# A change to a kernel

A Trainium2 kernel in raw Bass for eight cores. Each change is traced through the code before it is run; then its result is given, and at the end why.

## The inputs

From the reference program:

~~~python
D_MODEL = 1024
BATCH = 1
SEQ = 4096
DEPTH = 1
GRID_W = 64
CTX_LEN = 256
D_MIX = D_MODEL
D_A = D_MIX // 2
D_B = D_MIX - D_A
CHUNK = 128
SGU_GROUPS = 4
SGU_CH = D_A // SGU_GROUPS
NA_HEAD_DIM = 64
NA_HEADS = D_B // NA_HEAD_DIM
WIN_R = 8
WIN_C = 16
D_IN = 3 * D_A + 4 * D_B
BRANCH_WIDTHS = (D_A, D_A, D_A, D_B, D_B, D_B, D_B)
SPLIT_POINTS = tuple(int(s) for s in np.cumsum(BRANCH_WIDTHS)[:-1])
KV_START = 3 * D_A + D_B
KV_END = 3 * D_A + 3 * D_B
EPS = 1e-6
NEG_INF = -1e30
kernel_name = "hybrid_sgu_natten_prefix_block"
_drawn_inputs = setup_inputs
def setup_inputs(seed: int = 0) -> dict:
    key = jax.random.key(seed)
    ks = jax.random.split(key, 16)
    f32 = jnp.float32
    nrm = lambda k, shape: jax.random.normal(k, shape, dtype=f32)
    return {
        "x": nrm(ks[0], (BATCH, SEQ, D_MODEL)),
        "c": nrm(ks[1], (BATCH, D_MODEL)),
        "ctx": nrm(ks[2], (BATCH, CTX_LEN, D_MODEL)),
        "c_ctx": nrm(ks[3], (D_MODEL,)),
        "w_ada": nrm(ks[4], (DEPTH, D_MODEL, 3 * D_MODEL)) * (0.5 * D_MODEL ** -0.5),
        "b_ada": nrm(ks[5], (DEPTH, 3 * D_MODEL)) * 0.02,
        "norm_g": 1.0 + 0.02 * nrm(ks[6], (DEPTH, D_MODEL)),
        "w_in": nrm(ks[7], (DEPTH, D_MODEL, D_IN)) * D_MODEL ** -0.5,
        "sgu_norm_g": 1.0 + 0.02 * nrm(ks[8], (DEPTH, D_A)),
        "w_spatial": nrm(ks[9], (DEPTH, SGU_GROUPS, CHUNK, CHUNK)) * CHUNK ** -0.5,
        "b_spatial": nrm(ks[10], (DEPTH, SGU_GROUPS, CHUNK)) * 0.02,
        "q_norm_g": 1.0 + 0.02 * nrm(ks[11], (DEPTH, NA_HEAD_DIM)),
        "k_norm_g": 1.0 + 0.02 * nrm(ks[12], (DEPTH, NA_HEAD_DIM)),
        "rpb": nrm(ks[13], (DEPTH, NA_HEADS, 2 * WIN_R - 1, 2 * WIN_C - 1)) * 0.02,
        "w_out": nrm(ks[14], (DEPTH, D_MIX, D_MODEL)) * D_MIX ** -0.5,
    }
def setup_inputs(seed=0):
    import zlib
    import numpy as np
    out = dict(_drawn_inputs(seed))
    spreads = {}
    factors = {'ctx': 5.773,
     'b_ada': 6.379,
     'norm_g': 8.0,
     'sgu_norm_g': 8.0,
     'b_spatial': 8.0,
     'q_norm_g': 8.0,
     'k_norm_g': 8.0,
     'rpb': 8.0}
    for name, (base, spread) in spreads.items():
        noise = np.random.default_rng([zlib.crc32(name.encode()), seed]).standard_normal(out[name].shape)
        drawn = base * np.exp(spread * noise) if base else spread * noise
        out[name] = __import__('jax').numpy.asarray(drawn.astype(out[name].dtype))
    for name, factor in factors.items():
        out[name] = (out[name] * factor).astype(out[name].dtype)
    return out
~~~

## The kernel

This version passes the check below. Parts that the changes do not touch are left out, as marked.

~~~python
from contextlib import ExitStack
import numpy as np
import concourse.bass as bass
from concourse import mybir
F32 = mybir.dt.float32
F32R = mybir.dt.float32r
ACT = mybir.ActivationFunctionType
ALU = mybir.AluOpType
AX = mybir.AxisListType
CORES = 8
P = 128
D = 1024
KT = D // P
SEQ, CTX = 4096, 256
DA = 512
GROUPS = 4
H, DH = 8, 64
GW = 64
ROWS = SEQ // GW // CORES
OWN = ROWS * GW
OT = OWN // P
WR, WC = 8, 16
RPR, RPC = 2 * WR - 1, 2 * WC - 1
SLOTS = 2 * ROWS
LT = SLOTS * GW // P
TILES = LT + CTX // P
GR, HC = 4, 32
NG = OWN // P
KR, KC = GR + WR - 1, HC + WC // 2
LAT = KR * KC
KEYS = LAT + CTX
CR = 3
CHUNKS = [(r * KC, min(CR, KR - r) * KC) for r in range(0, KR, CR)] + [(LAT, P), (LAT + P, P)]
LC = len(CHUNKS) - 2
TR = KR + GR - 1
# ... lines 36 to 41 left out
FIRST = OT
LATE = FIRST - 1
# ... lines 44 to 48 left out
PRING = 4
SRING, AHEAD = 3, 3
V_STORES = 4
# ... lines 52 to 59 stand in the diff
COL_BANKS, TOK_BANKS = (0, 1, 2, 3), (4, 5, 6, 7)
B_SCORE = (2, 0)
B_PT, B_O = 4, (6, 7)
# ... lines 63 to 69 left out
def v_bank(t):
    return FIRST_V[t] if t < LATE else (6 if t % 2 else 0)
def key_turns(t, job):
    late = [(LATE, "v"), (FIRST, "k"), (FIRST, "v"), (FIRST + 1, "k"), (FIRST + 1, "v")]
# ... lines 74 to 76 left out
def build_program(nc):
# ... lines 78 to 83 left out
    wmod_d = inp("w_mod", [KT, P, 2 * D])
# ... lines 85 to 88 left out
    sgu_d = inp("sgu_norm_g", [1, DA])
    rpb_d = inp("rpb_rows", [NG // 2, H * TR * TW])
    mask_d = inp("mask", [NG, P, LAT])
    y_d = nc.dram_tensor("y", [OWN, D], F32, kind="ExternalOutput").ap()
    v_d = nc.dram_tensor("v_rows", [2, SLOTS, KC, DA], F32, kind="Internal").ap()
    table_d = nc.dram_tensor("bias_tables", [NG, HC, H * TR, KC], F32, kind="Internal").ap()
    es = ExitStack()
    def sb(name, shape, dt=F32, stack=es):
        return stack.enter_context(nc.sbuf_tensor(name, shape, dt))
    def overlay(name, *stages):
        made, most = [], 0
        for stage in stages:
            with ExitStack() as here:
                made.append([sb(n, s, dt, here) for n, s, dt in stage])
            most = max(most, sum(int(np.prod(s[1:])) for _, s, _ in stage))
        sb(name, [P, most])
        return made
    def sem(name):
# ... lines 107 to 117 stand in the diff
    v_sumsq, v_meansq, v_rstd = (sb(n, [P, OT, GROUPS]) for n in ("v_sumsq", "v_meansq", "v_rstd"))
    least, den, rden_col = sb("least", [P, SRING]), sb("den", [P, 2, H]), sb("rden_col", [P, H])
    bias, mask = [sb(f"bias{i}", [P, KEYS]) for i in range(BRING)], [sb(f"mask{i}", [P, LAT]) for i in range(2)]
    w_a = sb("w_a", [P, KT, 2, DA], F32R)
    raw = [sb(f"w_raw{i}", [P, DA]) for i in range(RAW)]
# ... lines 123 to 131 stand in the diff
        [(f"x_res{i}", [P, D], F32) for i in range(OT)] + [(f"result{i}", [P, DA], F32) for i in range(4)])
# ... lines 133 to 147 stand in the diff
        [("spread_pad", [P, OT * DA], F32), ("gate_cond", [P, D], F32), ("gate_tanh", [P, D], F32),
         ("branch_pad", [P, 2 * OWN], F32), ("w_gate0", [P, D], F32), ("w_gate1", [P, D], F32)],
        [("v_gate", [P, OT, DA], F32), ("mixed", [P, GROUPS, OWN], F32)]
        + [(f"branch{c}", [P, OWN], F32) for c in range(GROUPS)],
        [(f"v_win{i}", [P, DA], F32) for i in range(LC)]
        + [("p_T0", [P, len(CHUNKS), P], F32), ("p_T1", [P, len(CHUNKS), P], F32)]
# ... lines 154 to 160 stand in the diff
    p_T, v_win, rden = attending[LC:LC + 2], (attending[:LC], attending[LC + 2:LC + 2 + LC]), attending[-1]
    (junk,), (ws_T, bs_bc, sgu_bc), late_p_T = overlay(
        "at_spatial", [("junk", [P, D], F32)],
        [("ws_T", [P, GROUPS, P], F32), ("bs_bc", [P, GROUPS, P], F32), ("sgu_bc", [P, DA], F32)],
        [(f"p_T{i}", [P, len(CHUNKS), P], F32) for i in (2, 3)])
    p_T = (*late_p_T, *p_T)
    banks = es.enter_context(nc.psum_tensor("banks", [P, 8, DA], F32))
    bank_pairs = banks[:].rearrange("p b c -> p (b c)")
# ... lines 169 to 171 left out
    wmod_in = [sem(f"w_mod_in{i}") for i in range(3)]
# ... lines 173 to 176 left out
    vwin_in = [[sem(f"v_win_in{i}_{j}") for j in range(LC)] for i in range(2)]
    bias_in = [sem(f"bias_in{i}") for i in range(BRING)]
# ... lines 179 to 189 stand in the diff
    columns_in, rstd_spread = sem("x_columns_in"), sem("x_rstd_spread")
    x_turned, x_taken_act, x_taken_dve = sem("x_turned"), sem("x_taken_act"), sem("x_taken_dve")
# ... lines 192 to 206 left out
        sem(n) for n in ("gate_tanhed", "gate_cond_ready", "gate_used", "gate_summed",
                         "gate_spread", "gate_made"))
# ... lines 209 to 216 left out
    def w_slot(n):
        if n < NKV:
            return (w_b if n % 2 else w_a)[:, n // 2]
        return w_a[:, n % KT]
    def x_place(t):
        return {2: x_third, 3: x_fourth}.get(t, x_t[t % 2])
# ... lines 223 to 226 left out
    def taken(t, half):
        if t < 2:
            return x_taken_act, 2 * t + half + 1
        return (x_taken_dve, t - 1) if half else (x_taken_act, t + 3)
    def x_square_count(t):
        return t + 1 - (t >= 1) - (t >= 3)
    def normed_place(t):
        return (normed_first, normed_second, x_third, x_fourth)[t]
    def split_count(n):
# ... lines 236 to 241 stand in the diff
        ks = slice(4 * half, 4 * half + 4)
        return s_hi[t % 2][:, ks], s_lo[t % 2][:, ks]
    def three_products(bank, left, right, first, last):
        nc.tensor.matmul(bank, left[0], right[0], start=first, stop=False)
        nc.tensor.matmul(bank, left[0], right[1], start=False, stop=False)
        return nc.tensor.matmul(bank, left[1], right[0], start=False, stop=last)
    def sides(parity):
        return (slice(0, DH), slice(DH, P))[::1 - 2 * parity]
    def key_places(t, parity):
        rows, others = sides(parity)
        at = SLOT_OF[t] * GW if t < LT else SLOTS * GW + (t - LT) * P
        hi, lo = (k_T[side, parity:H:2, at:at + P] for side in (rows, others))
        return banks[rows, turn_bank(t)].rearrange("p (h c) -> p h c", h=H // 2), rows, hi, lo
    def query_piece(t, parity, row):
        rows, _ = sides(parity)
        groups, at = slice(t // 2 * 2, t // 2 * 2 + 2), slice(2 * (t % 2) + row, P, GR)
        src = banks[rows, TOK_BANKS[t]].rearrange("p (h r b c) -> p h r b c", h=H // 2, r=2, b=2)[:, :, row]
        return src, rows, *(q[rows, part, parity:H:2, groups, at] for part in range(2))
    def group_tokens(ap, g):
        rg, half = divmod(g, 2)
        rows = ap[:, :, rg * GR * GW:(rg + 1) * GR * GW].rearrange("p a (r c) -> p a r c", c=GW)
        return rows[:, :, :, half * HC:(half + 1) * HC]
    with es, nc.Block() as block:
        @block.sync
        def _(sp):
            def load_x(t):
                if t >= FIRST + 2:
                    sp.wait_ge(x_squared, x_square_count(t - 2))
                elif t >= FIRST:
                    sp.wait_ge(*x_norm_count(t - FIRST))
                sp.dma_start(x_place(t)[:], x_d[t]).then_inc(x_arrived(t)[0], 16)
            def load_columns(t):
                if t == FIRST:
                    sp.wait_ge(x_turned, 2)
                else:
                    sp.wait_ge(h_made, h_seq(t, 0))
# ... lines 278 to 286 stand in the diff
                sp.dma_start(raw[n % RAW][:], w_d[n]).then_inc(raw_in[n % RAW], 16)
            def store_v(t):
# ... lines 289 to 292 left out
                        sp.dma_start(v_d[half, SLOT_OF[t] + r], v_sb[t % 2][at:at + KC, :]).then_inc(v_out[t % 2], 16)
            sp.dma_start(cols[:], cols_d).then_inc(cols_in, 16)
# ... lines 295 to 308 stand in the diff
            load_x(FIRST + 2)
            load_columns(FIRST + 1)
            for t in range(LATE):
                store_v(t)
            for t in range(LATE, TILES):
# ... lines 314 to 317 left out
                if t < LT:
                    store_v(t)
                if t - LATE < NG:
                    g = t - LATE
# ... lines 322 to 326 left out
            sp.dma_start(bs_bc[:].rearrange("p g c -> p (g c)"), bs_d.to_broadcast([P, GROUPS * P])
                         ).then_inc(spatial_in, 16)
            sp.dma_start(sgu_bc[:], sgu_d.to_broadcast([P, DA])).then_inc(spatial_in, 16)
# ... lines 330 to 332 left out
            sp.dma_start(gate_cond[:], cond_d.to_broadcast([P, D])).then_inc(gate_cond_in, 16)
            for b in range(2):
                sp.wait_ge(v_out[b], V_STORES * 16 * LT // 2)
            def load_gate(k):
                if k >= 2:
                    sp.wait_ge(gate_used, k - 1)
                sp.dma_start(w_gate[k % 2][:], wgate_d[k]).then_inc(wgate_in[k % 2], 16)
            def copy_queries(parity, part):
                sp.wait_ge(turned_split, TILES + OT)
                rows, others = sides(parity)
# ... lines 343 to 345 left out
            def load_values(g, j):
# ... lines 347 to 354 left out
                rows = slice(GR * rg + CR * j, GR * rg + min(CR * (j + 1), KR))
                sp.dma_start(v_win[g % 2][j][0:CHUNKS[j][1], :], v_d[half, rows].rearrange("r c d -> (r c) d")
                             ).then_inc(vwin_in[g % 2][j], 16)
            def load_bias(t):
# ... lines 359 to 361 left out
                rows = bass.AP(table_d.tensor, (g * HC * H * TR + h * TR + GR - 1) * KC,
# ... lines 363 to 392 left out
            for t in range(BRING, ITEMS):
# ... lines 394 to 403 left out
                if 2 * H <= t < 2 * H + RAW:
                    load_w(NIN + KT + t - 2 * H)
# ... lines 406 to 408 left out
            for n in range(NIN + KT + RAW, NW):
                load_w(n)
            for r in range(2 * OT):
                i, half = divmod(r, 2)
                sp.wait_ge(result_ready, r + 1)
                sp.dma_start(y_d[i * P:(i + 1) * P, half * DA:(half + 1) * DA], result[r % 4][:]
# ... lines 415 to 418 left out
        def _(pool):
            nc.gpsimd.memset(ident[:], 0.0).then_inc(ident_cleared, 1)
            nc.gpsimd.memset(minus_half[:], -0.5).then_inc(half_ready, 1)
# ... lines 422 to 427 stand in the diff
            def root_x(t):
                pool.wait_ge(x_meaned, t + 1)
                nc.gpsimd.tensor_tensor(x_rstd[:, t:t + 1], x_meansq[:, t:t + 1], minus_half[:, 0:1],
                                        ALU.pow).then_inc(x_rooted, 1)
            def root_heads(i):
                pool.wait_ge(meaned, i + 1)
# ... lines 434 to 454 stand in the diff
                if t + 2 < TILES:
                    root_x(t + 2)
                root_heads(t)
            def split_w(n):
                pool.wait_ge(w_hi, n + 1)
                w = w_slot(n)
                nc.gpsimd.tensor_tensor(w[:, 1, :], raw[n % RAW][:], w[:, 0, :].bitcast(F32), ALU.subtract
                                        ).then_inc(w_split_pool, 1)
            for t in range(OT):
                root_heads(TILES + t)
            for n in POOL_SPLITS:
                split_w(n)
# ... lines 467 to 478 left out
            for c in range(GROUPS):
                pool.wait_ge(ga_silued, c + 1)
                pool.wait_ge(branch_used, GROUPS)
                nc.gpsimd.tensor_tensor(branch[c][:], branch[c][:], mixed[:, c, :], ALU.mult
# ... lines 483 to 485 left out
        @block.tensor
        def _(pe):
# ... lines 488 to 496 stand in the diff
                    last = nc.tensor.transpose(banks[:, B_X[t][half], k * P:(k + 1) * P],
                                               normed_place(t)[:, at:at + P], ident[:])
# ... lines 499 to 507 stand in the diff
            def tile_product(t, bank, weights, k):
                rows = slice(t * P, (t + 1) * P) if t < OT else slice(0, P)
                left = ((act_hi, act_lo) if t < OT else (s_hi[t % 2], s_lo[t % 2]))
                return three_products(banks[:, bank], [a[:, k, rows] for a in left],
                                      [weights[:, k, 0, :], weights[:, k, 1, :]], k == 0, k == KT - 1)
            def turn_heads(i, bank):
                pe.wait_ge(qk_normed, i + 1)
                for k in range(H // 2):
                    at = slice(k * P, (k + 1) * P)
                    last = nc.tensor.transpose(banks[:, bank, at], qkn[i % 2][:, at], ident[:])
                last.then_inc(turned, 1)
            def turn_keys(t):
                if t < 2:
                    pe.wait_ge(v_copied, t + 2)
                elif t == 2:
                    pe.wait_ge(qk_normed, FIRST)
                else:
# ... lines 525 to 542 stand in the diff
                for weights, first_banks, done in ((w_a, FIRST_K, k_done), (w_b, FIRST_V, v_done)):
                    for t, bank in enumerate(first_banks):
# ... lines 545 to 550 stand in the diff
                pe.wait_ge(qk_normed, t - 1 if t >= FIRST + 2 else FIRST_K.index(k_bank(t)) + 1)
                for k in range(KT):
                    last = tile_product(t, k_bank(t), w_a, k)
                last.then_inc(k_done, 1)
                if key_turns(t, "k") is not None:
                    turn_keys(key_turns(t, "k"))
            def values(t):
                if t == FIRST:
                    pe.wait_ge(qk_normed, FIRST_K.index(v_bank(t)) + 1)
                else:
                    pe.wait_ge(v_copied, 1 if t == LATE else t - 1)
# ... lines 562 to 564 left out
                if key_turns(t, "v") is not None:
                    turn_keys(key_turns(t, "v"))
            values(LATE)
# ... lines 568 to 591 left out
            def queries_free(t):
                if t == 0:
                    pe.wait_ge(h_made, h_seq(TILES - 1, 1) + 1)
                if t in (1, 3):
                    pe.wait_ge(qk_normed, LT + 1 + t // 2)
# ... lines 597 to 692 left out
            def out_products(i, half, second):
                rows = slice(i * P, (i + 1) * P)
# ... lines 695 to 745 left out
        def _(act):
            def round_w(n):
# ... lines 748 to 754 left out
                elif n >= NKV:
                    act.wait_ge(k_done, TILES)
                nc.scalar.activation(w_slot(n)[:, 0, :], raw[n % RAW][:], ACT.Copy).then_inc(w_hi, 1)
            def square_x(t):
                act.wait_ge(*x_arrived(t))
                if t >= 2:
                    act.wait_ge(x_squared, x_square_count(t) - 1)
                nc.scalar.activation(junk[:], x_place(t)[:], ACT.Square, accum_out=x_sumsq[:, t:t + 1]
                                     ).then_inc(x_squared, 1)
            def norm_x(t):
# ... lines 765 to 782 stand in the diff
                                     banks[:, B_X[t][half]].rearrange("p (k c) -> p k c", k=4), ACT.Copy
                                     ).then_inc(x_taken_act, 1)
            def make_first_h(j):
                act.wait_ge(cols_made, j + 1)
                if j == 0:
                    for half in range(2):
                        act.wait_ge(*taken(FIRST - 1, half))
                if j >= 2:
                    act.wait_ge(h_split, j - 1)
                nc.scalar.activation(hf[j % 2][:, 0:FIRST * P], xn_T[:, j, :], ACT.Identity, scale=a_col[:, 0, j:j + 1],
                                     bias=b_col[:, 0, j:j + 1]).then_inc(h_made, 1)
                act.wait_ge(h_made, j + 1)
                nc.scalar.activation(act_hi[:, j, 0:FIRST * P], hf[j % 2][:, 0:FIRST * P], ACT.Copy
                                     ).then_inc(h_rounded, 1)
            def round_h(t, half):
                s = h_seq(t, half)
# ... lines 799 to 806 stand in the diff
                                                bias=b_col[:, int(t >= LT), j:j + 1])
                last.then_inc(h_rounded, 1)
            def square_heads(i):
# ... lines 810 to 817 left out
                nc.scalar.activation(squares[:], banks[:, bank], ACT.Square).then_inc(squared, 1)
            def copy_v(t):
                act.wait_ge(v_done, t + 1)
                if 2 <= t < LT:
                    act.wait_ge(v_out[t % 2], V_STORES * 16 * (t // 2))
                nc.scalar.activation(v_sb[t % 2][:] if t < LT else v_ctx[:, t - LT, :], banks[:, v_bank(t)],
                                     ACT.Copy).then_inc(v_copied, 1)
            def round_keys(t):
                act.wait_ge(turned, t + 1)
                for parity in range(2):
                    src, rows, hi, _ = key_places(t, parity)
                    nc.scalar.activation(hi, src, ACT.Identity, scale=cols[rows, C_GK:C_GK + 1]).then_inc(turned_hi, 1)
            def round_queries(t):
                act.wait_ge(turned, TILES + t + 1)
                for parity in range(2):
                    for row in range(2):
                        src, rows, hi, _ = query_piece(t, parity, row)
                        last = nc.scalar.activation(hi, src, ACT.Identity, scale=gq[rows])
# ... lines 836 to 842 stand in the diff
            take_x(0, 0)
            norm_x(3)
# ... lines 845 to 866 stand in the diff
            copy_v(0)
            for half in range(2):
                round_h(FIRST, half)
# ... lines 870 to 877 stand in the diff
            for half in range(2):
                round_h(FIRST + 1, half)
            for t in range(FIRST, TILES):
# ... lines 881 to 883 left out
                if t + 2 < TILES:
                    square_x(t + 2)
                square_heads(t)
                if key_turns(t, "k") is not None:
# ... lines 888 to 892 left out
                if key_turns(t, "v") is not None:
# ... lines 894 to 898 left out
            nc.scalar.activation(gate_tanh[:], gate_cond[:], ACT.Tanh, scale=0.5).then_inc(gate_tanhed, 1)
# ... lines 900 to 910 left out
            for c in range(GROUPS):
                act.wait_ge(gb_done, c + 1)
                nc.scalar.activation(sg_T[:, c, :], banks[:, COL_BANKS[c]], ACT.Tanh, scale=0.5).then_inc(gb_tanhed, 1)
# ... lines 914 to 918 left out
            for t in range(OT):
                act.wait_ge(va_done, t + 1)
                nc.scalar.activation(v_gate[:, t, :], banks[:, TOK_BANKS[t]], ACT.Gelu).then_inc(va_gelued, 1)
# ... lines 922 to 926 left out
                for g in range(GROUPS):
                    at = slice(g * P, (g + 1) * P)
                    last = nc.scalar.activation(squares[:, at], v_gate[:, t, at], ACT.Square,
                                                accum_out=v_sumsq[:, t, g:g + 1])
# ... lines 931 to 936 left out
            for c in range(GROUPS):
                act.wait_ge(ua_done, c + 1)
                act.wait_ge(mix_biased, OT)
                nc.scalar.activation(branch[c][:], banks[:, COL_BANKS[c]], ACT.Gelu).then_inc(ua_gelued, 1)
# ... lines 941 to 952 left out
            def copy_probs(t):
# ... lines 954 to 958 left out
                rows = CHUNKS[0][1]
# ... lines 960 to 967 left out
            def round_outa(c):
                act.wait_ge(outa_made, c + 1)
                act.wait_ge(ga_done, GROUPS)
                nc.scalar.activation(act_hi[:, c, :], branch[c][:], ACT.Copy).then_inc(outa_rounded, 1)
# ... lines 972 to 999 left out
        def _(dve):
            def split_w(n):
                dve.wait_ge(w_hi, n + 1)
                w = w_slot(n)
                nc.vector.tensor_tensor(w[:, 1, :], raw[n % RAW][:], w[:, 0, :].bitcast(F32), ALU.subtract
                                        ).then_inc(w_split, 1)
            def mean_x(t):
                if t in (1, 3):
                    dve.wait_ge(x_squared_dve, 1 + t // 2)
                else:
                    dve.wait_ge(x_squared, x_square_count(t))
                nc.vector.tensor_scalar(x_meansq[:, t:t + 1], x_sumsq[:, t:t + 1], 1.0 / D, EPS,
                                        ALU.mult, ALU.add).then_inc(x_meaned, 1)
            def take_x(t):
                dve.wait_ge(x_turned, 2 * t + 2)
                nc.vector.tensor_copy(xn_T[:, 4:KT, t * P:(t + 1) * P],
                                      banks[:, B_X[t][1]].rearrange("p (k c) -> p k c", k=4)).then_inc(x_taken_dve, 1)
# ... lines 1017 to 1037 left out
            def sum_heads(i):
# ... lines 1039 to 1046 left out
                nc.vector.tensor_scalar(h_meansq[:, i % 2], h_sumsq[:, i % 2], 1.0 / DH, EPS, ALU.mult, ALU.add).then_inc(meaned, 1)
            def norm_heads(i):
# ... lines 1049 to 1052 left out
                nc.vector.tensor_tensor(
                    qkn[i % 2][:].rearrange("p (h d) -> p h d", h=H), banks[:, bank].rearrange("p (h d) -> p h d", h=H),
                    h_rstd[:, i % 2].unsqueeze(2).to_broadcast([P, H, DH]), ALU.mult).then_inc(qk_normed, 1)
            def split_keys(t):
                for parity in range(2):
                    src, rows, hi, lo = key_places(t, parity)
                    dve.wait_ge(turned_hi, 2 * t + parity + 1)
                    last = nc.vector.scalar_tensor_tensor(
                        out=lo, in0=src, scalar=cols[rows, C_GK:C_GK + 1], in1=hi.bitcast(F32),
                        op0=ALU.mult, op1=ALU.subtract)
                last.then_inc(turned_split, 1)
            def split_queries(t):
                for parity in range(2):
                    dve.wait_ge(turned_hi, 2 * (TILES + t) + parity + 1)
                    for row in range(2):
                        src, rows, hi, lo = query_piece(t, parity, row)
                        for b in range(2):
                            last = nc.vector.scalar_tensor_tensor(
# ... lines 1071 to 1102 stand in the diff
                                    ).then_inc(consts_ready, 1)
# ... lines 1104 to 1141 stand in the diff
            for half in range(2):
                modulate(FIRST, half)
            sum_heads(1)
# ... lines 1145 to 1149 left out
            for half in range(2):
                modulate(FIRST + 1, half)
            split_keys(0)
# ... lines 1153 to 1160 stand in the diff
                if t + 1 < TILES:
                    for half in range(2):
                        split_h(t + 1, half)
                if t + 2 < TILES:
                    mean_x(t + 2)
                sum_heads(t)
                if key_turns(t, "k") is not None:
# ... lines 1168 to 1180 stand in the diff
                        split_w(NKV + k)
                if key_turns(t, "v") is not None:
                    split_keys(key_turns(t, "v"))
            split_keys(TILES - 1)
            for k in range(4, KT):
                split_w(NKV + k)
            dve.wait_ge(gate_tanhed, 1)
            nc.vector.scalar_tensor_tensor(out=gate_cond[:], in0=gate_tanh[:], scalar=1.0, in1=gate_cond[:],
                                           op0=ALU.add, op1=ALU.mult).then_inc(gate_cond_ready, 1)
            dve.wait_ge(gate_cond_ready, 1)
            def sum_gate(k):
                dve.wait_ge(wgate_in[k % 2], 16 * (k // 2 + 1))
                nc.vector.tensor_tensor_reduce(
                    out=w_gate[k % 2][:], in0=w_gate[k % 2][:], in1=gate_cond[:], scale=0.5, scalar=0.0,
                    op0=ALU.mult, op1=ALU.add, accum_out=gate_col[:, k:k + 1]).then_inc(gate_used, 1)
            for k in range(HALF):
                split_w(NKV + KT + k)
# ... lines 1198 to 1252 left out
            for t in range(OT):
                dve.wait_ge(mix_done, t + 1)
                nc.vector.tensor_tensor(mixed[:, :, t * P:(t + 1) * P],
                                        banks[:, TOK_BANKS[t]].rearrange("p (g c) -> p g c", g=GROUPS), bs_bc[:],
                                        ALU.add).then_inc(mix_biased, 1)
# ... lines 1258 to 1260 left out
            for c in range(GROUPS):
                dve.wait_ge(ua_gelued, c + 1)
                nc.vector.scalar_tensor_tensor(out=mixed[:, c, :], in0=branch[c][:], scalar=0.5,
                                               in1=mixed[:, c, :], op0=ALU.mult, op1=ALU.mult).then_inc(branch_used, 1)
            split_w(n + HALF)
            dve.wait_ge(gate_spread, 1)
            nc.vector.tensor_copy(gate_bc[:], bank_pairs[:, 0:D]).then_inc(gate_made, 1)
# ... lines 1268 to 1322 left out
            def scale_gate(g):
                dve.wait_ge(recip_turned, g + 1)
                gate = group_tokens(sg_T[:], g)
                nc.vector.tensor_tensor(gate, by_group(B_O[1 - g % 2]), gate, ALU.mult).then_inc(gate_scaled, 1)
            def gate_outputs(g):
# ... lines 1328 to 1330 left out
                nc.vector.tensor_tensor(out, by_group(B_O[g % 2]), out, ALU.mult).then_inc(outb_made, 1)
# ... lines 1332 to 1371 left out
def window_masks(core):
    rows = SEQ // GW
# ... lines 1374 to 1390 left out
    return masks.reshape(NG, P, LAT)
def kernel(x, c, ctx, c_ctx, w_ada, b_ada, norm_g, w_in, sgu_norm_g, w_spatial, b_spatial, q_norm_g, k_norm_g, rpb,
# ... lines 1393 to 1396 left out
    x2, ctx2 = f(x)[0].reshape(SEQ // GW, GW, D), f(ctx)[0].reshape(CTX // P, P, D)
    column = lambda v: f(v).reshape(-1, P).T
    cond = f(c).reshape(1, D)
    b = f(b_ada)[0]
    both = lambda v: np.tile(f(v)[0], 2)[:, None]
    cols = np.concatenate([column(f(norm_g)[0]), column(b[:D]), column(b[D:2 * D]), column(b[2 * D:]),
# ... lines 1403 to 1409 stand in the diff
    weights = np.concatenate([np.stack([k_b, v_b], axis=1).reshape(2 * KT, P, DA), q_b, g_b, v_a, u_a, g_a, out])
    shared = {
        "cols": cols, "cond": cond, "w_mod": w_mod, "w_gate": w_gate, "weights": weights,
        "w_spatial_t": f(w_spatial)[0].transpose(2, 0, 1).reshape(P, GROUPS * P),
        "b_spatial": f(b_spatial)[0].reshape(1, GROUPS * P), "sgu_norm_g": f(sgu_norm_g),
# ... lines 1415 to 1418 left out
    for core in range(CORES):
        slots = [SLOT_OF[t] + r for t in range(LT) for r in range(2)]
        tiles = x2[[grid_row(core, s) for s in slots]].reshape(LT, P, D)
        rows = np.concatenate([tiles, ctx2])
        table_rows = [list(range(TR)) for _ in range(NG // 2)]
        if core == 0:
            table_rows[0][:GR] = range(RPR - GR, RPR)
        in_maps.append({
            **shared, "x_rows": rows, "x_columns": rows[FIRST:].reshape(-1, P, KT, P).transpose(0, 3, 2, 1), "mask": window_masks(core),
            "rpb_rows": np.stack([padded[:, picked] for picked in table_rows]).reshape(NG // 2, H * TR * TW)})
# ... lines 1429 to 1433 left out
~~~

## The check

Each version is built for the chip and then run in the instruction-level simulator with its race detector on. The run must end, and the outputs must be finite and agree with the reference within bounds. A version can fail by a data race, a semaphore race, a deadlock, NaN or inf, wrong values, a read of memory that it has not written, or a refusal by the build. The simulator fills memory that was never written with NaN and refuses most reads of bytes that still belong to an earlier tile.

## Change 1, to the kernel above

~~~diff
--- before.py
+++ after.py
@@ -52,8 +52,8 @@
 NKV, NIN, NW = 2 * KT, 7 * KT, 9 * KT
 C_NORM, C_SHIFT, C_SCALE, C_GATE, C_COND, C_GQ, C_GK, NCOL = (*(i * KT for i in range(5)), 6 * KT, 6 * KT + 1, 6 * KT + 2)
 SLOT_OF = [GR + 2 * i for i in range(OT)] + [0, 2, GR + ROWS, GR + ROWS + 2]
-B_COND = (2, 6)
-B_X = ((4, 1), (0, 5), (2, 3), (4, 1))
+B_MOD, QUADS = 4, 4
+B_X = ((7, 1), (0, 5), (2, 3), (6, 1))
 B_RSTD = 4
 B_TURN = (1, 2, 3)
 FIRST_K, FIRST_V = (7, 5, 0, 1), (6, 2, 3)
@@ -107,11 +107,11 @@
         return es.enter_context(nc.semaphore(name))
     ident = sb("ident", [P, P])
     cols = sb("cols_sb", [P, NCOL])
-    mods, gate_col = sb("mods", [P, 2, 2, KT]), sb("gate_col", [P, KT])
+    gate_col = sb("gate_col", [P, KT])
     scale1 = sb("scale1", [P, KT])
-    cond_tanh, cond_col = sb("cond_tanh", [P, 2 * KT]), sb("cond_col", [P, 2 * KT])
+    cond_tanh, pick = sb("cond_tanh", [P, 2 * KT]), sb("pick", [P, 2])
     gq = sb("gq_scaled", [P, 1])
-    a_col, b_col, scaled = (sb(n, [P, 2, KT]) for n in ("a_col", "b_col", "scaled"))
+    a_col, b_col = (sb(n, [P, 2, KT]) for n in ("a_col", "b_col"))
     minus_half = sb("minus_half", [P, 16])
     x_sumsq, x_meansq, x_rstd = (sb(n, [P, TILES]) for n in ("x_sumsq", "x_meansq", "x_rstd"))
     h_sumsq, h_meansq, h_rstd = (sb(n, [P, 2, H]) for n in ("h_sumsq", "h_meansq", "h_rstd"))
@@ -123,9 +123,9 @@
     act_hi, act_lo = sb("act_hi", [P, KT, OWN], F32R), sb("act_lo", [P, KT, OWN], F32R)
     v_ctx = sb("v_ctx", [P, CTX // P, DA])
     gate_bc = sb("gate_bc", [P, D])
-    weighted = gate_bc
+    square_out = gate_bc
     (*w_mod, xn_T), (k_T,) = overlay(
-        "at_keys", [(f"w_mod{i}", [P, 2, D], F32) for i in range(3)] + [("xn_T", [P, KT, FIRST * P], F32)],
+        "at_keys", [(f"w_mod{i}", [P, KT, 2 * P], F32) for i in range(3)] + [("xn_T", [P, KT, FIRST * P], F32)],
         [("k_T", [P, H, SLOTS * GW + CTX], F32R)])
     (w_b,), (q,), out_bufs = overlay(
         "at_queries", [("w_b", [P, KT, 2, DA], F32R)], [("q", [P, 2, H, NG, P], F32R)],
@@ -133,15 +133,15 @@
     x_res, result = out_bufs[:OT], out_bufs[OT:]
     x_t, (sg_T,) = overlay("at_silu", [(f"x_t{i}", [P, D], F32) for i in range(2)],
                            [("silu_gT", [P, GROUPS, OWN], F32)])
-    (cond_latent, cond_context), (qkn0, qkn1, _, squares), at_scores = overlay(
-        "at_scores", [("cond_latent", [P, D], F32), ("cond_context", [P, D], F32)],
+    (cond_st, *mod_part), (qkn0, qkn1, _, squares), at_scores = overlay(
+        "at_scores", [("cond_st", [P, KT, P // QUADS], F32)] + [(f"mod_part{i}", [P, 2 * P], F32) for i in range(2)],
         [("qkn0", [P, DA], F32), ("qkn1", [P, DA], F32), ("context_pad", [P, D], F32), ("squares", [P, DA], F32)],
         [(f"scores{i}", [P, KEYS], F32) for i in range(SRING)])
-    cond, qkn, scores = (cond_latent, cond_context), (qkn0, qkn1), at_scores
-    (normed_first, _, x_third, weighted0, normed_second, weighted1, x_fourth), streaming, spreading, gating, attending = overlay(
+    qkn, scores = (qkn0, qkn1), at_scores
+    (normed_first, _, x_third, _, normed_second, _, x_fourth), streaming, spreading, gating, attending = overlay(
         "at_stream",
         [("normed_first", [P, D], F32), ("start_pad", [P, D], F32)]
-        + [(n, [P, D], F32) for n in ("x_third", "weighted_context0", "normed_second", "weighted_context1", "x_fourth")],
+        + [(n, [P, D], F32) for n in ("x_third", "second_pad", "normed_second", "third_pad", "x_fourth")],
         [("x_cols", [P, KT, P], F32), ("hf0", [P, GROUPS * P], F32), ("hf1", [P, GROUPS * P], F32)]
         + [(n, [P, KT, P], F32R) for n in ("s_hi0", "s_hi1", "s_lo0", "s_lo1")]
         + [("v_sb0", [P, DA], F32), ("v_sb1", [P, DA], F32)],
@@ -154,7 +154,6 @@
         + [(f"v_win{LC + i}", [P, DA], F32) for i in range(LC)]
         + [("stream_pad", [P, DA], F32), ("rden", [P, DA], F32)])
     x_cols, hf0, hf1, s_hi0, s_hi1, s_lo0, s_lo1, v_sb0, v_sb1 = streaming
-    weighted_context = (weighted0, weighted1)
     hf, s_hi, s_lo, v_sb = (hf0, hf1), (s_hi0, s_hi1), (s_lo0, s_lo1), (v_sb0, v_sb1)
     gate_cond, gate_tanh, w_gate = spreading[1], spreading[2], spreading[4:6]
     v_gate, mixed, branch = gating[0], gating[1], gating[2:]
@@ -179,11 +178,10 @@
     mask_in = [sem(f"mask_in{i}") for i in range(2)]
     xres_in, y_out = sem("x_res_in"), [sem(f"y_out{i}") for i in range(4)]
     ident_cleared, ident_ready, half_ready = sem("ident_cleared"), sem("ident_ready"), sem("half_ready")
-    consts_ready, cond_tanhed, cond_made, cond_spread = (
-        sem("consts_ready"), sem("cond_tanhed"), sem("cond_made"), sem("cond_spread"))
-    cond_ready, context_cond_ready = sem("cond_ready"), sem("context_cond_ready")
-    mods_ready, cols_made = sem("mods_ready"), sem("cols_made")
-    context_weighted, context_mods, context_cols = sem("context_weighted"), sem("context_mods"), sem("context_cols")
+    consts_ready, cond_tanhed, cond_cleared, cond_made, picked, pick_made = (
+        sem(n) for n in ("consts_ready", "cond_tanhed", "cond_cleared", "cond_made", "picked", "pick_made"))
+    mods_summed, mods_taken, mods_turned, cols_made = (
+        sem(n) for n in ("mods_summed", "mods_taken", "mods_turned", "cols_made"))
     w_hi, w_split, w_split_pool, w_used = sem("w_hi"), sem("w_split"), sem("w_split_pool"), sem("w_used")
     x_squared, x_meaned, x_rooted, x_normed = sem("x_squared"), sem("x_meaned"), sem("x_rooted"), sem("x_normed")
     x_squared_dve, x1_normed = sem("x_squared_dve"), sem("x1_normed")
@@ -236,6 +234,9 @@
         if n in POOL_SPLITS:
             return w_split_pool, n - POOL_SPLITS.start + 1
         return w_split, n + 1 - (len(POOL_SPLITS) if n >= POOL_SPLITS.stop else 0)
+    def mod_places(j):
+        at = 2 * P + 4 * (j % 2)
+        return banks[:, B_MOD, at:at + 2], banks[:, B_MOD, at + 2:at + 4]
     def h_seq(t, half):
         return KT + 2 * (t - FIRST) + half
     def h_parts(t, half):
@@ -278,9 +279,8 @@
                 sp.dma_start(x_cols[:], x_cols_d[t - FIRST]).then_inc(columns_in, 16)
             def load_mod(j):
                 if j >= 3:
-                    sp.wait_ge(mods_ready, 2 * (j - 2))
-                    sp.wait_ge(context_weighted, 2 * (j - 2))
-                sp.dma_start(w_mod[j % 3][:].rearrange("p s d -> p (s d)"), wmod_d[j]).then_inc(wmod_in[j % 3], 16)
+                    sp.wait_ge(mods_summed, j - 2)
+                sp.dma_start(w_mod[j % 3][:].rearrange("p k c -> p (k c)"), wmod_d[j]).then_inc(wmod_in[j % 3], 16)
             def load_w(n):
                 if n >= RAW:
                     sp.wait_ge(*split_count(n - RAW))
@@ -295,14 +295,12 @@
             for t in range(FIRST):
                 load_x(t)
             load_mod(0)
-            load_w(0)
-            load_w(1)
             load_mod(1)
-            for j in range(1, KT):
+            for j in range(KT):
                 load_w(2 * j)
                 load_w(2 * j + 1)
-                if j + 1 < KT:
-                    load_mod(j + 1)
+                if j + 2 < KT:
+                    load_mod(j + 2)
             load_x(FIRST)
             load_columns(FIRST)
             load_x(FIRST + 1)
@@ -422,6 +420,7 @@
             pool.wait_ge(ident_cleared, 1)
             nc.gpsimd.affine_select(out=ident[:], in_=ident[:], compare_op=ALU.not_equal, fill=1.0, base=0,
                                     pattern=[[-1, P]], channel_multiplier=1).then_inc(ident_ready, 1)
+            nc.gpsimd.memset(cond_st[:], 0.0).then_inc(cond_cleared, 1)
             pool.wait_ge(half_ready, 1)
             for b in range(BRING):
                 nc.gpsimd.memset(bias[b][:, LAT:KEYS], 0.0).then_inc(bias_cleared, 1)
@@ -434,21 +433,10 @@
                 if i >= 2:
                     pool.wait_ge(qk_normed, i - 1)
                 nc.gpsimd.tensor_tensor(h_rstd[:, i % 2], h_meansq[:, i % 2], minus_half[:, 0:H], ALU.pow).then_inc(rooted, 1)
-            def weigh_context(j):
-                if j == 0:
-                    pool.wait_ge(context_cond_ready, 1)
-                pool.wait_ge(wmod_in[j % 3], 16 * (j // 3 + 1))
-                for s in range(2):
-                    if j:
-                        pool.wait_ge(context_mods, 2 * j + s - 1)
-                    nc.gpsimd.tensor_tensor(weighted_context[s][:], w_mod[j % 3][:, s, :], cond[1][:], ALU.mult
-                                            ).then_inc(context_weighted, 1)
             for t in range(FIRST):
                 root_x(t)
-            for j in range(KT):
-                weigh_context(j)
-                if j >= KT - 2:
-                    root_x(FIRST + j + 2 - KT)
+            for t in range(FIRST, FIRST + 2):
+                root_x(t)
             for i in range(FIRST):
                 root_heads(i)
             for t in range(FIRST, TILES):
@@ -488,9 +476,7 @@
             def turn_x(t, half):
                 if half == 0:
                     pe.wait_ge(*x_norm_count(t))
-                if t == 2:
-                    pe.wait_ge(cond_ready, 1)
-                elif t == LATE:
+                if t == LATE:
                     pe.wait_ge(*taken(0, half))
                 for k in range(4):
                     at = (4 * half + k) * P
@@ -499,9 +485,7 @@
                 last.then_inc(x_turned, 1)
             def spread_rstd(t):
                 pe.wait_ge(x_rooted, t + 1)
-                if t == FIRST:
-                    pe.wait_ge(*taken(LATE, 0))
-                else:
+                if t > FIRST:
                     pe.wait_ge(h_made, h_seq(t, 0))
                 nc.tensor.transpose(banks[:, B_RSTD, 0:P], x_rstd[:, t:t + 1].to_broadcast([P, P]), ident[:]
                                     ).then_inc(rstd_spread, 1)
@@ -525,18 +509,33 @@
                     pe.wait_ge(turned_split, t - 2)
                 turn_heads(t, turn_bank(t))
             pe.wait_ge(ident_ready, 1)
-            pe.wait_ge(cond_made, 1)
-            for i in range(2):
-                for k in range(KT):
-                    at, column = B_COND[i] * DA + k * P, i * KT + k
-                    last = nc.tensor.transpose(bank_pairs[:, at:at + P],
-                                               cond_col[:, column:column + 1].to_broadcast([P, P]), ident[:])
-                last.then_inc(cond_spread, 1)
             for t in range(FIRST):
                 for half in range(2):
                     turn_x(t, half)
-            pe.wait_ge(cond_ready, 1)
-            pe.wait_ge(context_cond_ready, 1)
+            def sum_mods(j):
+                if j == 0:
+                    pe.wait_ge(cond_made, 1)
+                else:
+                    pe.wait_ge(mods_taken, j)
+                pe.wait_ge(wmod_in[j % 3], 16 * (j // 3 + 1))
+                for k in range(KT):
+                    rows = slice(k % QUADS * (P // QUADS), (k % QUADS + 1) * (P // QUADS))
+                    last = nc.tensor.matmul(banks[rows, B_MOD, 0:2 * P], cond_st[:, k, :], w_mod[j % 3][:, k, :],
+                                            start=(k < QUADS), stop=(k >= KT - QUADS))
+                last.then_inc(mods_summed, 1)
+            def turn_mods(j):
+                if j == 0:
+                    pe.wait_ge(pick_made, 1)
+                elif j >= 2:
+                    pe.wait_ge(cols_made, j - 1)
+                pe.wait_ge(mods_taken, j + 1)
+                for s in range(2):
+                    last = nc.tensor.matmul(mod_places(j)[s], mod_part[j % 2][:, s * P:(s + 1) * P], pick[:],
+                                            start=True, stop=True)
+                last.then_inc(mods_turned, 1)
+            for j in range(2):
+                sum_mods(j)
+                turn_mods(j)
             for j in range(KT):
                 pe.wait_ge(w_split, 2 * j + 2)
                 pe.wait_ge(h_split, j + 1)
@@ -545,6 +544,8 @@
                         last = tile_product(t, bank, weights, j)
                         if j == KT - 1:
                             last.then_inc(done, 1)
+                    if j + 2 < KT:
+                        (sum_mods if weights is w_a else turn_mods)(j + 2)
                     if j == KT - 1 and weights is w_a:
                         spread_rstd(FIRST)
             def keys(t):
@@ -765,18 +766,15 @@
                 act.wait_ge(x_rooted, t + 1)
                 nc.scalar.activation(normed_place(t)[:], x_place(t)[:], ACT.Copy, scale=x_rstd[:, t:t + 1]
                                      ).then_inc(x_normed, 1)
-            def sum_context(j, s):
-                act.wait_ge(context_weighted, 2 * j + s + 1)
-                nc.scalar.activation(weighted_context[s][:], weighted_context[s][:], ACT.Copy, scale=0.5,
-                                     accum_out=mods[:, 1, s, j:j + 1]).then_inc(context_mods, 1)
+            def take_mods(j):
+                act.wait_ge(mods_summed, j + 1)
+                if j >= 2:
+                    act.wait_ge(mods_turned, j - 1)
+                nc.scalar.activation(mod_part[j % 2][:], banks[:, B_MOD, 0:2 * P], ACT.Copy).then_inc(mods_taken, 1)
             def tanh_cond():
                 act.wait_ge(cols_in, 16)
                 nc.scalar.activation(cond_tanh[:], cols[:, C_COND:C_COND + 2 * KT], ACT.Tanh, scale=0.5
                                      ).then_inc(cond_tanhed, 1)
-            def take_cond():
-                act.wait_ge(cond_spread, 1)
-                nc.scalar.activation(cond_latent[:], bank_pairs[:, B_COND[0] * DA:B_COND[0] * DA + D], ACT.Copy
-                                     ).then_inc(cond_ready, 1)
             def take_x(t, half):
                 act.wait_ge(x_turned, 2 * t + half + 1)
                 nc.scalar.activation(xn_T[:, 4 * half:4 * half + 4, t * P:(t + 1) * P],
@@ -799,8 +797,6 @@
                 act.wait_ge(h_made, s + 1)
                 if t >= FIRST + 2:
                     act.wait_ge(v_done, t - 1)
-                elif t == FIRST + 1:
-                    act.wait_ge(context_mods, 2 * KT)
                 for k in range(4):
                     j, at = 4 * half + k, slice(k * P, (k + 1) * P)
                     last = nc.scalar.activation(h_parts(t, half)[0][:, k], hf[s % 2][:, at], ACT.Identity,
@@ -836,7 +832,6 @@
                     last.then_inc(turned_hi, 1)
             tanh_cond()
             square_x(0)
-            take_cond()
             norm_x(0)
             square_x(2)
             norm_x(2)
@@ -845,22 +840,20 @@
             take_x(0, 1)
             take_x(1, 0)
             take_x(1, 1)
+            take_x(2, 0)
+            take_x(3, 0)
+            take_mods(0)
+            make_first_h(0)
+            take_mods(1)
             round_w(0)
             round_w(1)
-            take_x(2, 0)
-            take_x(3, 0)
-            make_first_h(0)
             for j in range(1, KT):
+                make_first_h(j)
                 round_w(2 * j)
                 round_w(2 * j + 1)
-                sum_context(j - 1, 0)
-                if j == 1:
-                    sum_context(0, 1)
-                make_first_h(j)
-                if j == KT - 1:
-                    square_x(FIRST)
-                if j > 1:
-                    sum_context(j - 1, 1)
+                if j + 1 < KT:
+                    take_mods(j + 1)
+            square_x(FIRST)
             square_x(FIRST + 1)
             square_heads(0)
             square_heads(1)
@@ -870,8 +863,6 @@
             copy_v(1)
             square_heads(2)
             copy_v(2)
-            for s in range(2):
-                sum_context(KT - 1, s)
             copy_v(LATE)
             round_keys(0)
             square_heads(LATE)
@@ -1071,32 +1062,30 @@
                                 out=lo[:, :, b], in0=src[:, :, b], scalar=gq[rows], in1=hi[:, :, b].bitcast(F32),
                                 op0=ALU.mult, op1=ALU.subtract)
                 last.then_inc(turned_split, 1)
-            def sum_latent(j, s):
-                dve.wait_ge(wmod_in[j % 3], 16 * (j // 3 + 1))
-                if j or s:
-                    dve.wait_ge(mods_ready, 2 * j + s)
-                else:
-                    dve.wait_ge(x_squared_dve, 2)
-                nc.vector.tensor_tensor_reduce(
-                    out=weighted[:], in0=w_mod[j % 3][:, s, :], in1=cond[0][:], scale=0.5, scalar=0.0,
-                    op0=ALU.mult, op1=ALU.add, accum_out=mods[:, 0, s, j:j + 1]).then_inc(mods_ready, 1)
             def make_cols(j):
-                dve.wait_ge(mods_ready, 2 * j + 2)
-                nc.vector.tensor_scalar(b_col[:, 0, j:j + 1], mods[:, 0, 0, j:j + 1],
-                                        cols[:, C_SHIFT + j:C_SHIFT + j + 1], None, ALU.add)
-                nc.vector.tensor_scalar(a_col[:, 0, j:j + 1], mods[:, 0, 1, j:j + 1], scale1[:, j:j + 1],
+                dve.wait_ge(mods_turned, j + 1)
+                shift, scale = mod_places(j)
+                nc.vector.tensor_scalar(b_col[:, :, j], shift, cols[:, C_SHIFT + j:C_SHIFT + j + 1], None, ALU.add)
+                nc.vector.tensor_scalar(a_col[:, :, j], scale, scale1[:, j:j + 1],
                                         cols[:, C_NORM + j:C_NORM + j + 1], ALU.add, ALU.mult).then_inc(cols_made, 1)
             def square_x(t):
                 dve.wait_ge(*x_arrived(t))
                 if t > 1:
                     dve.wait_ge(x_squared_dve, 1)
                 nc.vector.tensor_tensor_reduce(
-                    out=weighted[:], in0=x_place(t)[:], in1=x_place(t)[:], scale=1.0, scalar=0.0, op0=ALU.mult,
+                    out=square_out[:], in0=x_place(t)[:], in1=x_place(t)[:], scale=1.0, scalar=0.0, op0=ALU.mult,
                     op1=ALU.add, accum_out=x_sumsq[:, t:t + 1]).then_inc(x_squared_dve, 1)
             dve.wait_ge(cond_tanhed, 1)
-            nc.vector.scalar_tensor_tensor(out=cond_col[:], in0=cond_tanh[:], scalar=1.0,
-                                           in1=cols[:, C_COND:C_COND + 2 * KT], op0=ALU.add, op1=ALU.mult
-                                           ).then_inc(cond_made, 1)
+            dve.wait_ge(cond_cleared, 1)
+            halves = lambda ap: ap.rearrange("p (c k) -> p c k", c=2)
+            nc.vector.scalar_tensor_tensor(out=cond_st[:, :, 0:2].rearrange("p k c -> p c k"), in0=halves(cond_tanh[:]),
+                                           scalar=1.0, in1=halves(cols[:, C_COND:C_COND + 2 * KT]), op0=ALU.add,
+                                           op1=ALU.mult).then_inc(cond_made, 1)
+            dve.wait_ge(ident_ready, 1)
+            nc.vector.tensor_reduce(pick[:], ident[:].rearrange("p (q c) -> p c q", q=QUADS)[:, 0:2, :], AX.X, ALU.add
+                                    ).then_inc(picked, 1)
+            dve.wait_ge(picked, 1)
+            nc.vector.tensor_scalar(pick[:], pick[:], 0.5, None, ALU.mult).then_inc(pick_made, 1)
             dve.wait_ge(cols_in, 16)
             nc.vector.tensor_scalar(scale1[:], cols[:, C_SCALE:C_SCALE + KT], 1.0, None, ALU.add)
             nc.vector.tensor_scalar(gq[:], cols[:, C_GQ:C_GQ + 1], -DH ** -0.5, None, ALU.mult
@@ -1104,38 +1093,27 @@
             mean_x(0)
             square_x(1)
             mean_x(1)
-            dve.wait_ge(cond_spread, 2)
-            nc.vector.tensor_copy(cond_context[:], bank_pairs[:, B_COND[1] * DA:B_COND[1] * DA + D]
-                                  ).then_inc(context_cond_ready, 1)
             dve.wait_ge(x_rooted, 2)
             nc.vector.tensor_scalar(normed_place(1)[:], x_place(1)[:], x_rstd[:, 1:2], None, ALU.mult
                                     ).then_inc(x1_normed, 1)
             mean_x(2)
             square_x(3)
             mean_x(3)
-            dve.wait_ge(cond_ready, 1)
-            dve.wait_ge(consts_ready, 1)
-            for s in range(2):
-                sum_latent(0, s)
-            make_cols(0)
             take_x(2)
             take_x(3)
-            split_w(0)
-            split_w(1)
+            dve.wait_ge(consts_ready, 1)
+            make_cols(0)
             for j in range(KT):
-                if j and j + 1 < KT:
-                    sum_latent(j + 1, 0)
                 dve.wait_ge(h_rounded, j + 1)
                 own = slice(0, FIRST * P)
                 nc.vector.tensor_tensor(act_lo[:, j, own], hf[j % 2][:, own], act_hi[:, j, own].bitcast(F32),
                                         ALU.subtract).then_inc(h_split, 1)
-                if j + 1 < KT:
-                    if j == 0:
-                        sum_latent(1, 0)
-                    sum_latent(j + 1, 1)
+                if j == 0:
+                    make_cols(1)
+                split_w(2 * j)
+                split_w(2 * j + 1)
+                if 0 < j < KT - 1:
                     make_cols(j + 1)
-                    split_w(2 * j + 2)
-                    split_w(2 * j + 3)
             mean_x(FIRST)
             mean_x(FIRST + 1)
             sum_heads(0)
@@ -1153,8 +1131,6 @@
             norm_heads(2)
             sum_heads(LATE)
             for t in range(FIRST, TILES):
-                if t + 1 == LT:
-                    dve.wait_ge(context_cols, 2)
                 if FIRST < t < TILES - 1:
                     for half in range(2):
                         modulate(t + 1, half)
@@ -1168,13 +1144,6 @@
                     split_keys(key_turns(t, "k"))
                 if t == FIRST:
                     norm_heads(LATE)
-                if t == FIRST + 1:
-                    dve.wait_ge(context_mods, 2 * KT)
-                    nc.vector.tensor_tensor(b_col[:, 1], mods[:, 1, 0], cols[:, C_SHIFT:C_SHIFT + KT], ALU.add)
-                    nc.vector.tensor_tensor(scaled[:, 1], mods[:, 1, 1], scale1[:], ALU.add).then_inc(context_cols, 1)
-                    dve.wait_ge(context_cols, 1)
-                    nc.vector.tensor_tensor(a_col[:, 1], scaled[:, 1], cols[:, C_NORM:C_NORM + KT], ALU.mult
-                                            ).then_inc(context_cols, 1)
                 norm_heads(t)
                 if t == TILES - 1:
                     for k in range(4):
@@ -1403,7 +1372,8 @@
                            column(cond), column(c_ctx),
                            both(q_norm_g), both(k_norm_g)], axis=1)
     channels = f(w_ada)[0].T.reshape(3, KT, P, D)
-    w_mod, w_gate = channels[0:2].transpose(1, 2, 0, 3).reshape(KT, P, 2 * D), channels[2]
+    w_mod = f(w_ada)[0][:, :2 * D].reshape(KT, P, 2, KT, P).transpose(3, 1, 0, 2, 4).reshape(KT, P, 2 * D)
+    w_gate = channels[2]
     blocks = f(w_in)[0].reshape(KT, P, 7, DA).transpose(2, 0, 1, 3)
     u_a, v_a, g_a, q_b, k_b, v_b, g_b = blocks
     out = f(w_out)[0].reshape(2, KT // 2, P, 2, DA).transpose(0, 3, 1, 2, 4).reshape(2 * KT, P, DA)
~~~

### Trace

1. The hunks, in order.
- Constants: `B_COND` goes, `B_MOD, QUADS = 4, 4` comes, and `B_X` becomes `((7,1),(0,5),(2,3),(6,1))`.
- Buffers: `mods`, `cond_col`, `scaled` and the weighted buffers go. `pick` [128,2], `cond_st` [128,8,32] and two `mod_part` [128,256] come. `w_mod` becomes [128,8,256], and `weighted` becomes `square_out`.
- Semaphores: `cond_cleared`, `picked`, `pick_made`, `mods_summed`, `mods_taken` and `mods_turned` replace the old ones. `mod_places` names bank 4, fp32 columns 256–259 or 260–263.
- SP: `load_mod` waits on `mods_summed` and runs one tile further ahead.
- Pool: a memset of `cond_st`; `weigh_context` goes.
- PE: the spreads of cond go; `sum_mods` and `turn_mods` come.
- ACT: `take_mods` replaces `sum_context` and `take_cond`.
- DVE: `make_cols` reads PSUM for both conditions; `pick` is built; the loop is reordered.
- Host: `w_mod` has a new layout.

2. Is the algebra right? The host's axes (k,p,s,j,c) become (j,p,k,s,c), so `w_mod[:,k,:]` holds 128 shift columns and then 128 scale columns of output block j. `cond_st[:,k,0:2]` holds (tanh+1)·cond for latent and context; the other 30 columns are zero. Row 32q+c of the bank collects k=q and k=q+4. `pick[p,c]` is the sum over q of `ident[p,32q+c]`, times 0.5, so the product gives [128,2] with both conditions summed. `b_col[:, :, j]` and `a_col[:, :, j]` have shape [128,2], as does the source. The values agree with the old formula.

3. Is the accumulation right? `start=(k < QUADS)` fires for k=0..3, each in its own 32-partition quadrant, and k=4..7 add. The Trainium skill's PSUM page says `first_mm` clears one bank by the quadrants written, so no group clears another. `turn_mods` uses start on all quadrants of bank 4, but always between complete sums. Every row 0–127 of columns 0–255 is written before ACT reads it. The data values are safe.

4. Are the overlays safe? `cond_st` takes columns 0–255 of its area, `mod_part0` 256–511 and `mod_part1` 512–767; `qkn0` and `qkn1` cover 0–1023. `norm_heads(0)` follows `k_done`, raised in PE trip j=7, while `turn_mods(7)` is in trip 5. MATMULs complete in order, so the old bytes are dead. `w_mod` keeps 2048 columns. `s_hi1` and `s_lo1` lie over pads that nothing writes now, so dropping the `context_mods` wait in `round_h` is harmless.

5. Is `w_mod` reuse ordered? `load_mod(3)` waits `mods_summed >= 1`, which is `sum_mods(0)`; `load_mod(7)` waits 5, which is `sum_mods(4)`. Both name the slot's last reader.

6. Could there be a deadlock? `take_mods(0)` and `take_mods(1)` need only PE's opening pairs. `turn_mods(2)`, in PE trip 0, waits `mods_taken >= 3` from ACT trip 1, which first needs `cols_made >= 2`. DVE gives that in trip 0 after `turn_mods(1)`. In a middle trip, `turn_mods(5)` in PE trip 3 needs ACT trip 4, which needs `make_cols(4)` from DVE trip 3, which needs `turn_mods(4)` from PE trip 2. `turn_mods(7)` in trip 5 needs ACT trip 6 and `make_cols(6)` from DVE trip 5. Every chain moves backward. RAW's value is left out; two or more slots are enough.

7. Are the moved banks free? Bank 7 is taken by ACT before `make_first_h(0)`, hence before `h_split >= 1` and the first product there. Bank 6 likewise. `turn_x(3,1)` reuses bank 1 after `taken(0,1)`. `spread_rstd(4)` writes bank 4 after `w_split >= 16`, which follows `make_cols(7)` on DVE. These orders close.

8. Is `pick` or `cond_st` read too early? `cond_cleared` precedes DVE's write and `cond_made` precedes PE's read. `picked` orders the scaling and `pick_made` the first turn. `scale1` is covered by `consts_ready`.

9. Bank 4 has three users: PE writes columns 0–255 and 256–263, ACT reads 0–255, DVE reads 256–263. Who orders DVE's reads against the others? At the opening PE runs `sum_mods(0)`, `turn_mods(0)`, `sum_mods(1)`, `turn_mods(1)`. `mods_turned = 1` releases `make_cols(0)`, which reads bank 4, columns 256–259, on all 128 partitions. `sum_mods(1)` waits only `pe.wait_ge(mods_taken, j)` with j=1, already met by `take_mods(0)`, and `wmod_in[1]`. It then writes columns 0–255 of the same bank in all four quadrants. Nothing waits for `cols_made`.

10. Does another wait close it? `turn_mods(1)` waits `mods_taken >= 2` only, because the `cols_made` branch begins at `elif j >= 2`. `take_mods(1)` on ACT waits `mods_summed >= 2`, so it too may read bank 4 beside DVE's `make_cols(0)`. The parity `4 * (j % 2)` separates addresses, not banks. The same page says any two engines on one bank and quadrant collide, even at disjoint columns.

11. Is it only the opening? `sum_mods(2)` follows `w_split >= 2`, which comes after `make_cols(1)`, so that trip is ordered. In trip 1, PE waits `w_split >= 4` and issues `sum_mods(3)`; DVE runs `make_cols(2)` after `split_w(3)`, the very increment that releases PE. `sum_mods(3)` needs `mods_taken >= 3`, which `turn_mods(2)` already had. So `make_cols(2)` and `sum_mods(3)` are unordered, and this recurs through `sum_mods(7)` against `make_cols(6)`.

12. Do the unchanged lines need the same overlap? `round_keys` and `split_keys` share a bank, yet each parity has its own 64 partitions and DVE waits for that parity's increment, so they stay in different quadrants. That pattern does not excuse `make_cols`, which spans all 128 partitions.

13. Weighing. Values, overlays, byte-level orders and progress all hold. The one fault is bank 4, read by DVE in `make_cols` while PE writes it in `sum_mods`, with no ordering wait. It is first met at `make_cols(0)` against `sum_mods(1)`. The remaining doubt is whether disjoint columns of one bank are flagged; the check counts a PSUM bank conflict as a data race. A data race is the forecast.

Verdict before the run: it fails with a data race (chance of passing: 36 in 100).

### Result

The version failed with a data race.

~~~text
PsumBankConflict: PSUM bank conflict (core 0): DVE READ(banks) and the earlier PE WRITE(banks) both use PSUM bank 4, partitions 0-31, and nothing orders them: the earlier instruction is PE instruction #47 and engine DVE is only synchronized with PE instructions through #42.
Prior Instruction I-694 :  PE Matmult out=[dt.float32@banks_set+2048:[[4096, 32], [1, 256]]] in=[dt.float32@w_mod1_set+1024:[[2048, 128], [1, 256]], dt.float32@cond_st_set+128:[[256, 128], [1, 32]]] start_tensor_calc=False stop_tensor_calc=True tile_size=(128, 32) tile_position=(0, 0) 
Current Instruction I-3678 : DVE TensorScalarPtr wait:S[mods_turned]>=1 out=[dt.float32@b_col_set:[[16, 128], [8, 2]]] in=[dt.float32@banks_set+2304:[[4096, 128], [1, 2]], dt.float32@cols_sb_set+8:[[50, 128], [1, 1]]] op0=AluOpType.add reverse0=False op1=AluOpType.bypass reverse1=False apply_transpose=False is_tensor_scalar_addr=False is_scalar_tensor_tensor=False is_tensor_tensor_scan=False negate_second_output=False 
~~~

## Trying a fix

Step 9 found this. DVE I-3678 is `make_cols(0)`'s shift read; PE I-694 is a `w_mod1` matmul of `sum_mods(1)`, partitions 0-31 of bank 4. Each `sum_mods(j)` must wait for `make_cols(j - 1)`, which also covers steps 10 and 11.

~~~diff
--- before.py
+++ after.py
@@ -518,4 +518,5 @@
                 else:
                     pe.wait_ge(mods_taken, j)
+                    pe.wait_ge(cols_made, j)
                 pe.wait_ge(wmod_in[j % 3], 16 * (j // 3 + 1))
                 for k in range(KT):
~~~

With `cols_made >= j`, `sum_mods(j)`, and through `mods_summed` also `take_mods(j)`, follow DVE's last bank 4 read. The new risk is deadlock. `sum_mods(j + 2)` in PE trip j needs `make_cols(j + 1)` from DVE trip j, or from trip 0 for j = 0; that needs `turn_mods(j + 1)` from an earlier PE trip or the opening. No cycle appears. Left-out waits or a second hidden conflict remain possible, but passing is likely. Chance of passing: 88 in 100.

The patched version passed the check.

The run confirms that `pe.wait_ge(cols_made, j)` builds and passes the check; it was not run on a chip. It cures the fault and gives up the overlap of `sum_mods(j)` with `make_cols(j - 1)`, which one bank does not allow. The cause's "also covers steps 10 and 11" credits too much: step 10's pair was already ordered. The `mods_taken` wait in `sum_mods` and the `elif j >= 2` wait add no order, and did not before the patch either: PE's `turn_mods(j - 1)` already waited for `mods_taken >= j`, and `take_mods(j)` follows `make_first_h(j - 1)`, which waits for `cols_made >= j`.

## Why change 1 failed

The deciding rule is that two engines on one PSUM bank and 32-partition quadrant must be ordered, even at disjoint columns; the Trainium skill's PSUM page gives it. Before the change `make_cols` read `mods` in SBUF, so these lines shared no bank with PE. By that page overlapping accesses on a chip raise `PSUM_COLLISION`, status 1004, and a colliding reader mostly gets wrong data.

The trace in hindsight. The forecast was right, and step 9 decided it. Step 11's later pairs recount correctly, though the failing run stopped at the first conflict.

Step 10 is false in "it too may read bank 4 beside DVE's `make_cols(0)`". ACT runs `make_first_h(0)` before `take_mods(1)`, and that waits for `cols_made >= 1`. For the same reason `turn_mods(1)`, behind `mods_taken >= 2`, also follows `make_cols(0)`. In the later trips too, `take_mods(j + 1)` comes after `make_first_h(j)`, so only `sum_mods` was unordered.

The result settles step 13's doubt: disjoint columns of one bank are flagged. Step 6 is false in saying that `take_mods(1)` needs only PE's opening pairs: on ACT it stands behind `make_first_h(0)`, which waits for DVE's `make_cols(0)`. This closes no cycle, because `make_cols(0)` needs only `turn_mods(0)` from that part of PE. Step 6's condition on RAW cannot be checked, since its value is left out. The patched version orders the opening pair and all of step 11's pairs.

To carry over. When a change packs a second result into free columns of a PSUM bank, check that every access to that bank by one engine is ordered against the accesses of the other engines to the same bank and quadrant, whichever columns they touch; alternating columns by parity orders nothing. Before adding further pairs, follow each engine's own earlier waits.
